# A change to a kernel

A Trainium2 kernel in raw Bass. Each change is traced through the code before it is run; then its result is given, and at the end why.

## The inputs

From the reference program:

~~~python
D_MODEL = 1024
BATCH = 1
SEQ = 512
DEPTH = 1
EPS = 1e-6
A_HEADS = 4
A_DK = 48
A_DV = 96
A_LOWRANK = 16
A_GATE_TAU = 16.0
A_CHUNK = 64
B_HEADS = 6
B_HEAD_DIM = 64
IDX_HEADS = 4
IDX_DIM = 32
B_TOPK_MAX = 256
B_QBLOCK = 32
C_HEADS = 6
C_HEAD_DIM = 64
C_PATTERNS = ((128, 1), (512, 4), (2048, 16))
C_QBLOCK = 128
D_WIDTH = 384
D_BLOCKS = 8
D_CONV = 4
D_C = 8.0
REL_BUCKETS = 32
REL_MAX_DIST = 2048
N_SOFTMAX_HEADS = B_HEADS + C_HEADS
N_BRANCH = 4
BRANCH_WIDTH = 384
MOE_GROUPS = 4
MOE_EXPERTS_PER_GROUP = 4
N_EXPERTS = MOE_GROUPS * MOE_EXPERTS_PER_GROUP
MOE_TOPK = 2
MOE_HIDDEN = 512
IN_SPLITS = (A_HEADS * A_DK, A_HEADS * A_DK, A_HEADS * A_DV, A_HEADS * A_DV, A_LOWRANK,
             B_HEADS * B_HEAD_DIM, B_HEADS * B_HEAD_DIM, B_HEADS * B_HEAD_DIM,
             IDX_HEADS * IDX_DIM, IDX_DIM, IDX_HEADS,
             C_HEADS * C_HEAD_DIM, C_HEADS * C_HEAD_DIM, C_HEADS * C_HEAD_DIM,
             D_WIDTH, D_WIDTH)
IN_TOTAL = sum(IN_SPLITS)
~~~

The reference program's inputs, by name, type and shape:

~~~text
x: float32 [1, 512, 1024]
w_in: float32 [1, 1024, 4404]
a_w2: float32 [1, 16, 192]
a_b2: float32 [1, 192]
a_gain: float32 [1, 384]
conv_w: float32 [1, 4, 384]
conv_b: float32 [1, 384]
lru_wr: float32 [1, 8, 48, 48]
lru_br: float32 [1, 384]
lru_wi: float32 [1, 8, 48, 48]
lru_bi: float32 [1, 384]
lru_lambda: float32 [1, 384]
w_gate: float32 [1, 4, 1024, 1024]
b_gate: float32 [1, 4, 1024]
w_branch: float32 [1, 4, 384, 1024]
w_out: float32 [1, 1024, 1024]
rel_bias: float32 [32, 12]
norm1: float32 [1, 1024]
norm2: float32 [1, 1024]
norm_f: float32 [1024]
moe_wrg: float32 [1, 1024, 4]
moe_brg: float32 [1, 4]
moe_wre: float32 [1, 1024, 16]
moe_bre: float32 [1, 16]
moe_wg: float32 [1, 16, 1024, 512]
moe_wu: float32 [1, 16, 1024, 512]
moe_wd: float32 [1, 16, 512, 1024]
~~~

## The kernel

This version passes the check below. Parts that the changes do not touch are left out, as marked.

~~~python
import math
from contextlib import ExitStack
import numpy as np
import concourse.bass as bass
from concourse import mybir
F32 = mybir.dt.float32
F16 = mybir.dt.float16
U32 = mybir.dt.uint32
I32 = mybir.dt.int32
ALU = mybir.AluOpType
ACT = mybir.ActivationFunctionType
AX = mybir.AxisListType
P = 128
T = 512
NT = T // P
D = 1024
KD = D // P
EPS = 1e-6
A_HEADS, A_DK, A_DV, A_RANK, A_TAU, A_CHUNK = 4, 48, 96, 16, 16.0, 64
NCH = T // A_CHUNK
HEADS, HD = 6, 64
IDX_HEADS, IDX_DIM = 4, 32
TOPK = 128
PATTERNS = ((128, 1), (512, 4), (2048, 16))
W = 384
KW = W // P
LRU_BLOCKS = 8
LRU_C = 8.0
BUCKETS, MAX_DIST = 32, 2048
NBR = 4
GROUPS, EPG = 4, 4
NE = GROUPS * EPG
HID = 512
KH = HID // P
CAP = 96
CHUNK = 2048
WSCALE = 64.0
HSCALE = 1.0 / 16
W16 = 1024.0
LAST = 2
AHEAD = 4
FIRST = 5
LOOK = 5
WARM = 12
NEAR = 2
SPLIT_AT = (1, 2, 3, 5, 6)
NOWHERE = 65536
SKEW = 16
STEP = P // SKEW
BIG = -1e30
TAKEN = -3e38
GELU_C = math.sqrt(2.0 / math.pi)
SPLITS = (("aq", 192), ("ak", 192), ("av", 384), ("ag", 384), ("alr", 16), ("bq", 384), ("bk", 384), ("bv", 384),
# ... lines 54 to 59 left out
PROJ = (("iq", "T"), ("ik", "ik"), ("aq0", "pack"), ("dx", "T"), ("dy", "T"), ("aqk", "pad"), ("av", "R"),
        ("ag", "R"), ("bq", "T"), ("bk", "T"), ("bv", "R"), ("cq", "T"), ("ck", "T"), ("cv", "R"))
WIDTH = dict(SPLITS)
CHUNKS, CEND = [], {}
# ... lines 64 to 72 left out
EARLY_M = 2
# ... lines 74 to 85 left out
NC_ = len(CHUNKS)
CS, CW, CLEN = 4, 5, KD * P
MAIN = (("iq", 1), ("ik", 1), ("aq0", 1), ("dx", 3), ("dy", 3), ("aqk", 3), ("av", 3),
        ("ag", 3), ("bq", 3), ("bk", 3), ("bv", 3), ("cq", 3), ("ck", 3), ("cv", 3), ("oTa", 3),
        ("early", NBR * EARLY_M), ("oTc", 3), ("oTb", 3), ("gate", NBR * (KD - EARLY_M)), ("hgT", 8), ("x2T", 8))
MEND = {}
# ... lines 92 to 109 left out
STEPS = []
# ... lines 111 to 115 left out
ROUTED = NE - LAST
_at = STEPS.index(("u", ROUTED, 0))
STEPS[_at:_at + 4] = STEPS[_at + 2:_at + 4] + STEPS[_at:_at + 2]
WHOLE = [kind == "d" and e % 2 == 1 for kind, e, _ in STEPS]
CUT = [c for c in range(len(STEPS)) if not WHOLE[c]]
def steps_to(kind, e):
    return STEPS.index((kind, e, 1)) + 1
def rel_bucket(dist):
    exact = BUCKETS // 2
    if dist < exact:
        return dist
    big = exact + int(np.float32(np.log(np.float32(dist) / np.float32(exact)) / np.float32(math.log(MAX_DIST / exact))
                                 * np.float32(BUCKETS - exact)))
    return min(big, BUCKETS - 1)
NCST = 3 * P + 20
# ... lines 131 to 159 left out
def build(nc, d, out):
    ctx = ExitStack()
    with ctx:
        sems = {}
        def S(name):
            if name not in sems:
                sems[name] = ctx.enter_context(nc.semaphore(name))
            return sems[name]
        arena = ctx.enter_context(nc.sbuf_tensor("arena", [P, 49292], F32))
        def view(at, *shape):
            n = int(np.prod(shape))
            v = arena[:, at:at + n]
            if len(shape) == 2:
                v = v.rearrange("p (a b) -> p a b", b=shape[1])
            elif len(shape) == 3:
                v = v.rearrange("p (a b c) -> p a b c", b=shape[1], c=shape[2])
            return v
# ... lines 177 to 181 left out
        XS = 13312
# ... lines 183 to 187 left out
        QKB = 17408
        bd = view(QKB, 2, KW, W)
        bqT, bkT = view(QKB, KW, T), view(QKB + 1536, KW, T)
        CVR = 20480
# ... lines 192 to 194 left out
        AR = 26624
        aqT, akT, av, ag = view(AR, 2, T), view(AR + 1024, 2, T), view(AR + 2048, NT, W), view(AR + 3584, NT, W)
        DR = 31744
# ... lines 198 to 201 left out
        OT = (DR + 1548, AR, AR + 1536, 36364)
# ... lines 203 to 208 left out
        GR = 40076
# ... lines 210 to 225 left out
        EW = [24576, 36864]
# ... lines 227 to 232 left out
        STAGE = [17408, 24576, 29696, 44172, 46220, 26624, 33292, 35340, 4096, 6144, 15360, 11264]
        SPLIT = [(40076, 41100), (42124, 43148), (37388, 38412), (0, 1024), (2048, 3072), (28672, 31744)]
        EARLY, READY = 5, 10
        NS, NW = len(STAGE), len(SPLIT)
        SLOT = [*range(READY), *range(FIRST), READY, *range(FIRST, READY - 2), READY + 1]
        for _c in range(len(SLOT), len(STEPS)):
            SLOT.append(SLOT[_c - NS])
        def landed(c):
            return 16 * SLOT[:c + 1].count(SLOT[c])
        def slot_free(c):
            last = max((i for i in range(c) if SLOT[i] == SLOT[c]), default=None)
            if last is None:
                return None
            return ("chunk_used", last + 1) if WHOLE[last] else ("split_done", CUT.index(last) + 1)
# ... lines 247 to 264 left out
        def sb(name, shape):
            return ctx.enter_context(nc.sbuf_tensor(name, shape, F32))
        cst = sb("cst", [P, NCST])
        tokid, lower = cst[:, 3 * P:3 * P + 4], cst[:, 3 * P + 4:3 * P + 20]
        cst16 = ctx.enter_context(nc.sbuf_tensor("cst16", [P, 2 * P], F16))
# ... lines 270 to 274 left out
        NROW = 74
# ... lines 276 to 304 left out
        sel16 = ctx.enter_context(nc.sbuf_tensor("sel16", [P, NT, NE], F16))
        selj = sb("selj", [P, 2, NT, NE])
        rank = ctx.enter_context(nc.sbuf_tensor("rank", [P, NT, NE], F16))
        total = sb("total", [P, 2])
        wsel = sb("wsel", [P, 2, NT])
        told = ctx.enter_context(nc.sbuf_tensor("told", [P, NT, 5, NE], F16))
        slotv = sb("slotv", [P, 3, NE])
        slotw = sb("slotw", [P, LAST])
        row_of = ctx.enter_context(nc.sbuf_tensor("row_of", [P, NE], U32))
        token_of = ctx.enter_context(nc.sbuf_tensor("token_of", [P, NE], U32))
        fits = ctx.enter_context(nc.sbuf_tensor("fits", [1, 1], I32))
        ps = [ctx.enter_context(nc.psum_tensor(f"bank{i}", [P, 512], F32)) for i in range(8)]
# ... lines 317 to 320 left out
        def y_bank(e):
            return ps[0:2] if e == NE - 1 else ps[4:6]
        MIXW = 20 + 1 + 1
        block = ctx.enter_context(nc.Block())
        def onehot_views(t):
            return (onehot[:, t, :].rearrange("p (c e) -> p c e", e=NE), slots.rearrange("p (c e) -> p c e", e=NE),
                    rank[:, t, :].unsqueeze(1).to_broadcast([P, P, NE]))
        def landed_count(c):
            return 16 * sum({"branch": 2, "pack": 3}.get(CHUNKS[j][0], 1) for j in range(c % CS, c + 1, CS))
        PACK0 = KD * 2 * A_DK
        def pad_columns(half_):
            return half_.rearrange("p (k a c) -> p k a c", a=2, c=64)
        def split_views(c, halves):
            kind, _, _, width = CHUNKS[c]
            dst, src = halves[c % CW], cstage[c % CS]
            if kind == "ik":
                return (dst.rearrange("p (k h c) -> p k h c", h=IDX_HEADS, c=IDX_DIM),
                        src[:, 0:KD * width].rearrange("p (k c) -> p k c", c=width).unsqueeze(2)
                        .to_broadcast([P, KD, IDX_HEADS, width]))
            if kind in ("pad", "pack"):
                return (dst.rearrange("p (a c) -> p a c", c=64)[:, :, 64 - A_DK:64],
                        src[:, 0:KD * width].rearrange("p (a c) -> p a c", c=A_DK))
            n = 2 * KW * P if kind == "branch" else KD * width
            return dst[:, 0:n], src[:, 0:n]
        def packed_views(c, halves):
            dst, src = pad_columns(halves[c % CW]), cstage[c % CS]
            iw0 = PACK0 + KD * A_RANK
            return ((dst[:, :, 0, 0:A_RANK], src[:, PACK0:iw0].rearrange("p (k n) -> p k n", n=A_RANK)),
                    (dst[:, :, 1, 0:IDX_HEADS], src[:, iw0:iw0 + KD * IDX_HEADS].rearrange("p (k n) -> p k n", n=IDX_HEADS)))
        @block.sync
        def _(sp_):
# ... lines 352 to 363 left out
                    return
                src = d["w_gate"][0, name] if kind == "gate" else d[name][0]
                if kind == "pack":
                    at = PACK0
                    for n, w in (("alr", A_RANK), ("iw", IDX_HEADS)):
                        sp_.dma_start(slot[:, at:at + KD * w].rearrange("p (k n) -> p k n", n=w),
                                      src.rearrange("(k p) n -> p k n", p=P)[:, :, COL0[n]:COL0[n] + w]).then_inc(landed, 16)
                        at += KD * w
                sp_.dma_start(slot[:, 0:KD * width].rearrange("p (k n) -> p k n", n=width),
                              src.rearrange("(k p) n -> p k n", p=P)[:, :, col:col + width]).then_inc(landed, 16)
            def stage_load(c):
                kind, e, hf = STEPS[c]
                k = 2 if kind == "d" else 4
                src = d["moe_w" + kind][0, e][k * P * hf:k * P * (hf + 1), :]
                src = src.rearrange("(k p) n -> p k n", k=k) if kind == "d" else src.rearrange("(p k) n -> p k n", k=k)
                sp_.dma_start(stage[c].rearrange("p (k n) -> p k n", k=k), src).then_inc(S(f"stage_landed{SLOT[c]}"), 16)
            for c in range(NC_):
                if c == CEND["early"] + 9:
                    sp_.wait_ge(S("o_done"), 2 * NT)
                    sp_.dma_start(hres, d["x"][0].rearrange("(t p) n -> p t n", p=P)).then_inc(S("xres_landed"), 16)
                    for e in range(EARLY):
                        stage_load(e)
                if CEND["cv"] + AHEAD <= c < CEND["cv"] + 2 * AHEAD:
                    i = c - CEND["cv"] - AHEAD
                    nothing = bass.AP(d["c_tab"].tensor, d["c_tab"].offset + (BUCKETS + 2) * (T + P), [(0, 2 * P), (1, D)])
                    sp_.dma_start(y_rows[2 * P * i:2 * P * (i + 1), :], nothing).then_inc(S(f"tokens_in{i}"), 16)
                mixer_load(c)
            sp_.wait_ge(S("merge_done"), 4 * KD)
            for c in range(EARLY, READY - 2):
                stage_load(c)
            for c in range(READY, READY + FIRST):
                sp_.wait_ge(S("split_done"), slot_free(c)[1])
                stage_load(c)
                if c == READY + FIRST - 2:
                    sp_.wait_ge(S("out_full"), KD)
                    for j in (READY - 2, READY - 1):
                        stage_load(j)
            for t in range(NT):
                sp_.wait_ge(S("x2_ready"), t + 1)
                sp_.dma_start(x2_rows[t * P:(t + 1) * P, :], xs[:, t, :]).then_inc(S("x2_stored"), 16)
            sp_.wait_ge(S("path_known"), 1)
            fit = sp_.value_load(fits[:, :], min_val=0, max_val=1)
            with sp_.If(fit):
                for c in range(READY + FIRST, len(STEPS)):
                    if slot_free(c):
                        sp_.wait_ge(S(slot_free(c)[0]), slot_free(c)[1])
                    elif c == READY + FIRST:
                        sp_.wait_ge(S("x2_stored"), 16 * NT)
                    else:
                        sp_.wait_ge(S("token_full"), 2)
                    stage_load(c)
                for i in range(2):
                    sp_.wait_ge(S(f"y_stored{i}"), 16 * (ROUTED // 2))
                for t in range(NT):
                    c = len(STEPS) - NS + t
                    if WHOLE[c]:
                        sp_.wait_ge(S("chunk_used"), c + 1)
                    else:
                        sp_.wait_ge(S("split_done"), CUT.index(c) + 1)
                    sp_.dma_start(yg[t], y_rows.rearrange("(j t p) n -> t p j n", j=2, p=P)[t]
                                  ).then_inc(S(f"tokens_in{t}"), 16)
            with sp_.Else():
                for i in range(READY):
                    sp_.wait_ge(S(f"stage_landed{i}"), 32 if i < FIRST else 16)
                sp_.wait_ge(S("split_done"), FIRST)
                for e in range(NE):
                    if e >= 2:
                        sp_.wait_ge(S("e_used"), e - 1)
                    s = e % 2
                    for w, name in ((wg, "moe_wg"), (wu, "moe_wu"), (wd, "moe_wd")):
                        sp_.dma_start(w[s], d[name][0, e].rearrange("(k p) n -> p k n", p=P)
                                      ).then_inc(S(f"e_landed{s}"), 16)
            for t in range(NT):
                sp_.wait_ge(S("y_done"), t + 1)
                sp_.dma_start(out[0, t * P:(t + 1) * P, :], onorm[:, t, :]).then_inc(S("stored"), 16)
            sp_.wait_ge(S("stored"), 16 * NT)
        @block.gpsimd
        def _(pool):
            pool.dma_start(cst[:, :], d["c_sq"]).then_inc(S("cst_landed"), 16)
            pool.memset(rows[:, :], 0.0).then_inc(S("pool_step"), 1)
            pool.dma_start(btab, d["c_tab"][0:BUCKETS + 2, :]).then_inc(S("btab_landed"), 16)
            pool.dma_start(relb[0:BUCKETS, :], d["rel_bias"]).then_inc(S("btab_landed"), 16)
            pool.dma_start(relb[BUCKETS:BUCKETS + 2, :], d["c_sel"]).then_inc(S("btab_landed"), 16)
            pool.memset(bd, 0.0).then_inc(S("pool_step"), 1)
            pool.memset(wa2[:, :], 0.0).then_inc(S("pool_step"), 1)
            pool.wait_ge(S("pool_step"), 3)
            bw = W // LRU_BLOCKS
            for m, name in enumerate(("lru_wr", "lru_wi")):
                for n in range(LRU_BLOCKS):
                    r = n * bw
                    while r < (n + 1) * bw:
                        e = min((n + 1) * bw, (r // P + 1) * P)
                        pool.dma_start(bd[r % P:r % P + e - r, m, r // P, n * bw:(n + 1) * bw],
                                       d[name][0, n, r - n * bw:e - n * bw, :]).then_inc(S("mixw_landed"), 16)
                        r = e
            pool.dma_start(wa2[:, :].rearrange("p (h c) -> p h c", c=64)[:, :, 64 - A_DK:64],
                           d["a_w2"][0].rearrange("r (h c) -> r h c", c=A_DK)).then_inc(S("mixw_landed"), 16)
            pool.dma_start(gain[:, :], d["a_gain"][0:1, :].to_broadcast([P, W])).then_inc(S("mixw_landed"), 16)
            pool.dma_start(wr[:, :, 0:GROUPS], d["moe_wrg"][0].rearrange("(k p) n -> p k n", p=P)
                           ).then_inc(S("wr_landed"), 16)
            pool.dma_start(wr[:, :, GROUPS:], d["moe_wre"][0].rearrange("(k p) n -> p k n", p=P)
                           ).then_inc(S("wr_landed"), 16)
            pool.dma_start(rbias[:, 0:GROUPS], d["moe_brg"][0:1, :].to_broadcast([P, GROUPS])).then_inc(S("wr_landed"), 16)
            pool.dma_start(rbias[:, GROUPS:], d["moe_bre"][0:1, :].to_broadcast([P, NE])).then_inc(S("wr_landed"), 16)
            pool.dma_start(cst16[:, :], d["c_half"]).then_inc(S("wr_landed"), 16)
            pool.wait_ge(S("bias_rows_ready"), 2)
            pool.dma_start(scratch[:, 0:SKEW, :], bias_rows.unsqueeze(1).to_broadcast([2 * HEADS, SKEW, T + P])
                           ).then_inc(S("scratch_stored"), 16)
            pool.wait_ge(S("scratch_stored"), 16)
            pool.wait_ge(S("attm_ready"), 2 * NT)
            for br in range(2):
                h0 = HEADS * (1 - br)
                for r in range(STEP):
                    toeplitz = bass.AP(scratch.tensor, scratch.offset + h0 * P * (T + P) + P - 1 - r,
                                       [(T + P - STEP, SKEW), (P * (T + P), HEADS), (1, T)])
                    pool.dma_start(bias[r:P:STEP, h0:h0 + HEADS, :], toeplitz).then_inc(S(f"bias_landed{br}"), 16)
            pool.wait_ge(S("o_done"), 2 * NT)
            pool.dma_start(gain2, d["norm2"][0:1, :].to_broadcast([P, D])).then_inc(S("gain2_landed"), 16)
            pool.wait_ge(S("merge_done"), NBR * EARLY_M)
            pool.dma_start(slots, d["c_slots"].to_broadcast([P, P * NE])).then_inc(S("gain2_landed"), 16)
            pool.wait_ge(S("x2_ready"), NT)
            pool.memset(xg, 0.0).then_inc(S("xg_clear"), 1)
            pool.wait_ge(S("x2_stored"), 16 * NT)
            pool.wait_ge(S("path_known"), 1)
            fit = pool.value_load(fits[:, :], min_val=0, max_val=1)
            with pool.If(fit):
                for n in range(ROUTED + 3):
                    if n == 4:
                        for t in range(NT):
                            pool.wait_ge(S(f"tokens_in{t}"), 32)
                        pool.dma_start(tok_iota, d["c_tab"][BUCKETS + 4:BUCKETS + 5, 0:T].to_broadcast([P, T])
# ... lines 495 to 516 left out
        def _(act):
            state = {"main": 0, "step": 0, "chunk": 0}
            def link(ins):
                state["step"] += 1
                ins.then_inc(S("act_step"), 1)
                act.wait_ge(S("act_step"), state["step"])
            def drain_main(fn):
                n = state["main"]
                act.wait_ge(S("main_full"), n + 1)
                fn(main[n % 2]).then_inc(S("main_empty"), 1)
                state["main"] = n + 1
            def csplit(c):
                kind, name, col, width = CHUNKS[c]
                act.wait_ge(S(f"c_landed{c % CS}"), landed_count(c))
                if c >= CW:
                    act.wait_ge(S(USED[c - CW][0]), USED[c - CW][1])
                if kind == "pack":
                    for views in packed_views(c, c_hi):
                        act.activation(*views, ACT.Copy, scale=WSCALE).then_inc(S("pack_hi"), 1)
                act.activation(*split_views(c, c_hi), ACT.Copy, scale=WSCALE).then_inc(S("c_hi_done"), 1)
# ... lines 537 to 539 left out
            def square(t):
                act.wait_ge(S(f"tokens_in{t}"), 16)
                act.activation(view(CVR + D * t, D), xs[:, t, :], ACT.Square,
                               accum_out=stat[:, 0, t:t + 1]).then_inc(S("ss_ready"), 1)
            def root(g):
                act.wait_ge(S("ss_ready"), g + 1)
                act.wait_ge(S("ss_dve"), g + 1)
                act.activation(stat[:, 2, 2 * g:2 * g + 2], stat[:, 0, 2 * g:2 * g + 2], ACT.Sqrt, scale=1.0 / D, bias=eps[:, 0:1]
                               ).then_inc(S("rms_ready"), 1)
# ... lines 549 to 569 left out
            def hi_main(dst, **kw):
                n = state["main"]
                act.wait_ge(S("main_full"), n + 1)
                act.activation(dst, main[n % 2][:, :], ACT.Copy, **kw).then_inc(S("main_hi"), 1)
                state["main"] = n + 1
            def tile_out(dst, scale=1.0, rows_=P, n=T):
                c = state["chunk"]
                if c + AHEAD < NC_:
                    csplit(c + AHEAD)
                state["chunk"] = c + 1
                kind = CHUNKS[c][0]
                drain_main(lambda b: act.activation(dst, b[0:rows_, 0:n] if kind != "R" else
                                                    b[:, :].rearrange("p (t c) -> p t c", c=P), ACT.Copy, scale=scale / WSCALE))
            def group_T(dst, scale=1.0):
                for c in range(KW):
                    tile_out(dst[:, c, :], scale)
            def group_R(dst):
                for c in range(KW):
                    tile_out(dst[:, :, c * P:(c + 1) * P])
# ... lines 589 to 680 left out
            def probs(n):
                i = (n // HEADS) % NT
                nk = (i + 1) * P
                act.wait_ge(S("lg_ready"), n + 1)
                if n >= 3:
                    act.wait_ge(S("pT_full"), n - 2)
                if n >= 2 * HEADS and n % HEADS == 0:
                    act.wait_ge(S("rl_ready"), n // HEADS - 1)
                act.activation(pr[n % 3][:, 0:nk], lg[n % 3][:, 0:nk], ACT.Exp, bias=nmx[:, n % 4:n % 4 + 1],
                               accum_out=lsum[:, (n // HEADS) % 2, n % HEADS:n % HEADS + 1]).then_inc(S("p_ready"), 1)
            def ptrans(n):
                i = (n // HEADS) % NT
                nk = (i + 1) * P
                act.wait_ge(S("pT_full"), n + 1)
                if n >= 2:
                    act.wait_ge(S("pT_used"), n - 1)
                act.activation(pT[:, n % 2, 0:nk], aux[n % 2][:, 0:nk], ACT.Copy).then_inc(S("pT_ready"), 1)
            def early_gate(g):
                col = half[:, 8 * (g % NBR) + g // NBR:8 * (g % NBR) + g // NBR + 1]
                drain_main(lambda b: act.activation(gate_early[g], b[:, :], ACT.Tanh, scale=0.5 / WSCALE, bias=col))
                csplit(state["chunk"] + AHEAD)
                state["chunk"] += 1
# ... lines 703 to 714 left out
            def merged_hi(m):
                act.wait_ge(S("merge_done"), NBR * (m + 1))
                act.activation(mh[:, m, :], merged[:, m, :], ACT.Copy, scale=0.5 / WSCALE).then_inc(S("mh_done"), 1)
# ... lines 718 to 736 left out
            def split(c):
                i = CUT.index(c)
                act.wait_ge(S(f"stage_landed{SLOT[c]}"), landed(c))
                if i >= NW:
                    act.wait_ge(S("chunk_used"), CUT[i - NW] + 1)
                act.activation(w_hi[i % NW], stage[c], ACT.Copy, scale=WSCALE).then_inc(S("hi_done"), 1)
# ... lines 743 to 768 left out
            def load_nf(to):
                act.dma_start(to, d["norm_f"].rearrange("(a n) -> a n", a=1).to_broadcast([P, D])).then_inc(S("nf_landed"), 16)
            def ending():
                def rms(t):
                    act.wait_ge(S("ss_ready"), NT // 2 + t + 1)
                    act.activation(stat[:, 2, t:t + 1], stat[:, 0, t:t + 1], ACT.Sqrt, scale=1.0 / D, bias=eps[:, 0:1]
                                   ).then_inc(S("rms_ready"), 1)
                for t in range(NT):
                    act.wait_ge(S("moe_done"), t + 1)
                    act.activation(onorm[:, t, :], hres[:, t, :], ACT.Square, accum_out=stat[:, 0, t:t + 1]).then_inc(S("ss_ready"), 1)
                    rms(t)
            act.wait_ge(S("path_known"), 1)
            fit = act.value_load(fits[:, :], min_val=0, max_val=1)
            with act.If(fit):
                def x_hi(e):
                    for j in range(2):
                        act.wait_ge(S("xgT_full"), 2 * e + j + 1)
                        if e >= 1:
                            act.wait_ge(S("chunk_used"), steps_to("u", e - 1))
                        act.activation(xgT[0][:, 4 * j:4 * j + 4, :].rearrange("p a b -> p (a b)"), ps[6 + j][:, 0:4 * CAP],
                                       ACT.Copy).then_inc(S("xhi_done"), 1)
# ... lines 790 to 841 left out
        def _(pe):
            state = {"main": 0, "chunk": 0}
            def main_bank():
                n = state["main"]
                if n >= 2:
                    pe.wait_ge(S("main_empty"), n - 1)
                return main[n % 2]
            def main_full(ins):
                ins.then_inc(S("main_full"), 1)
                state["main"] += 1
            def products(outb, lhs, rhs, first, last_):
                pe.matmul(outb, lhs[0], rhs[0], start=first, stop=False, skip_group_check=True)
                pe.matmul(outb, lhs[0], rhs[1], start=False, stop=False, skip_group_check=True)
                return pe.matmul(outb, lhs[1], rhs[0], start=False, stop=last_, skip_group_check=True)
            def next_chunk():
                c = state["chunk"]
                pe.wait_ge(S("c_split"), c + 1)
                state["chunk"] = c + 1
                return c_hi[c % CW], c_lo[c % CW]
            def tile_T(rows_=P):
                w = [v[:, 0:KD * rows_].rearrange("p (k n) -> p k n", n=rows_) for v in next_chunk()]
                b = main_bank()
                for k in range(KD):
                    last = products(b[0:rows_, :], [v[:, k, :] for v in w], (xh[:, k, :], xl[:, k, :]), k == 0, k == KD - 1)
                main_full(last)
            def rows_tile(b, xs_, width, last_column=False):
                w = [v[:, 0:KD * width].rearrange("p (k n) -> p k n", n=width) for v in next_chunk()]
                for t in range(NT):
                    for k in range(KD):
                        if t == 0 and k == KD - 1 and last_column:
                            pe.wait_ge(S("ml_done"), KD)
                        last = products(b[:, t * width:(t + 1) * width], [v[:, k, t * P:(t + 1) * P] for v in xs_],
                                        [v[:, k, :] for v in w], k == 0, k == KD - 1)
                return last
            def tile_R(width=P):
                main_full(rows_tile(main_bank(), (xh, xl), width))
            def proj_t(n=KW):
                for _ in range(n):
                    tile_T()
            def proj_r():
                for _ in range(KW):
                    tile_R()
# ... lines 884 to 886 left out
            def scaled_transpose(k, t):
                return pe.matmul(ps[k][:, t * P:(t + 1) * P], xs[:, t, k * P:(k + 1) * P], diag[:, t, :], start=True, stop=True)
# ... lines 889 to 984 left out
            def gla_att(t):
                if t >= 1:
                    pe.wait_ge(S("attm_ready"), 2 * t)
                for h in range(A_HEADS):
                    r = slice(64 * (h % 2), 64 * (h % 2) + 64)
                    c0 = (h // 2) * P
                    last = pe.matmul(aux[h % 2][:, c0:c0 + P], kd[r, h // 2, t * P:(t + 1) * P],
                                     aqT[r, h // 2, t * P:(t + 1) * P], start=True, stop=True, skip_group_check=True)
                last.then_inc(S("att_full"), 1)
# ... lines 994 to 1020 left out
            def to_T(src):
                for c in range(KW):
                    b = main_bank()
                    for t in range(NT):
                        last = pe.transpose(b[:, t * P:(t + 1) * P], src[:, t, c * P:(c + 1) * P], ident)
                    main_full(last)
            pe.wait_ge(S("oa_ready"), 1)
            to_T(oA)
            def unit(n):
                br, i, h = n // (NT * HEADS), (n // HEADS) % NT, n % HEADS
                q, k, v = ((cqT, ckT, cv), (bqT, bkT, bv))[br]
                return br, i, h, q, k, v
            def logits(n):
                br, i, h, q, k, v = unit(n)
                if n >= 2:
                    pe.wait_ge(S("lg_read"), n - 1)
                r = slice(64 * (h % 2), 64 * (h % 2) + 64)
                pe.matmul(lgb[n % 2][:, 0:(i + 1) * P], q[r, h // 2, i * P:(i + 1) * P], k[r, h // 2, 0:(i + 1) * P],
                          start=True, stop=True).then_inc(S("lg_full"), 1)
            def transp(n):
                br, i, h, q, k, v = unit(n)
                pe.wait_ge(S("p_ready"), n + 1)
                if n >= 2:
                    pe.wait_ge(S("pT_ready"), n - 1)
                for b in range(i + 1):
                    last = pe.transpose(aux[n % 2][:, b * P:(b + 1) * P], pr[n % 3][:, b * P:(b + 1) * P], ident)
                last.then_inc(S("pT_full"), 1)
            def attend(n):
                br, i, h, q, k, v = unit(n)
                pe.wait_ge(S("pT_ready"), n + 1)
                g = n // HEADS
                if h == 0 and g >= 2:
                    pe.wait_ge(S("o_done"), g - 1)
                for b in range(i + 1):
                    last = pe.matmul(ps[6 + g % 2][:, h * HD:(h + 1) * HD], pT[:, n % 2, b * P:(b + 1) * P],
                                     v[:, b, h * HD:(h + 1) * HD], start=(b == 0), stop=(b == i), skip_group_check=True)
                last.then_inc(S("pT_used"), 1)
# ... lines 1058 to 1063 left out
            def early_gates(upto):
                while step["n"] < upto:
                    k = step["n"] % KD
                    if k == 0:
                        step["w"] = [v[:, 0:KD * P].rearrange("p (k n) -> p k n", n=P) for v in next_chunk()]
                        step["bank"] = main_bank()
                    last = products(step["bank"][:, :], [v[:, k, :] for v in step["w"]], (xh[:, k, :], xl[:, k, :]),
                                    k == 0, k == KD - 1)
                    if k == KD - 1:
                        main_full(last)
                    step["n"] += 1
# ... lines 1075 to 1131 left out
            for e in range(NEAR):
                for t in range(NT):
                    last = pe.matmul(ps[7][:, 2 * e:2 * e + 2], onehot_near[:, t, :, e], told[:, t, 0:2, e],
                                     start=(t == 0), stop=(t == NT - 1))
            last.then_inc(S("token_full"), 1)
            pe.wait_ge(S("path_known"), 1)
            fit = pe.value_load(fits[:, :], min_val=0, max_val=1)
            with pe.If(fit):
                def all_tokens():
                    pe.wait_ge(S("onehot_ready"), 2 + NT)
                    for e in range(NE):
                        for t in range(NT):
                            last = pe.matmul(ps[4][:, 5 * e:5 * e + 5], onehot[:, t, :].rearrange("p (c e) -> p e c", e=NE)[:, e, :],
                                             told[:, t, :, e], start=(t == 0), stop=(t == NT - 1))
                    last.then_inc(S("token_full"), 1)
                def x_transposes(e):
                    pe.wait_ge(S("xg_landed"), 16 * (e + 1))
                    if e == 0:
                        pe.wait_ge(S("token_read"), 1)
                    else:
                        pe.wait_ge(S("xlo_done"), 2 * e)
                    for j in range(2):
                        for k in range(4):
                            last = pe.transpose(ps[6 + j][:, k * CAP:(k + 1) * CAP], xg[0:CAP, 4 * P * j + k:4 * P * (j + 1):4],
                                                ident[0:CAP, 0:CAP])
                        last.then_inc(S("xgT_full"), 1)
# ... lines 1158 to 1208 left out
                def put_back(t, i):
                    for j in range(2):
                        for part in range(2):
                            last = pe.matmul(sum_bank[t][j][:, :], onehot_T[i][0:CAP, t * P:(t + 1) * P],
                                             y16[(ROUTED + i) % 2][part][0:CAP, 512 * j:512 * (j + 1)],
                                             start=(i == 0 and part == 0), stop=(i == LAST - 1 and part == 1), skip_group_check=True)
                    return last
# ... lines 1216 to 1260 left out
        def _(dve):
            state = {"chain": "dve_step", "step": 0, "sig": {}, "chunk": 0, "main_hi": 0, "bank": 0}
            def link(ins):
                state["step"] += 1
                ins.then_inc(S(state["chain"]), 1)
                dve.wait_ge(S(state["chain"]), state["step"])
            def new_chain(name, sig):
                state.update(chain=name, step=0, sig=dict(sig))
            def sig(name, ins):
                n = state["sig"][name] = state["sig"].get(name, 0) + 1
                ins.then_inc(S(name), 1)
                dve.wait_ge(S(name), n)
            def tell(name, ins):
                state["sig"][name] = state["sig"].get(name, 0) + 1
                ins.then_inc(S(name), 1)
            ts, tt, stt = dve.tensor_scalar, dve.tensor_tensor, dve.scalar_tensor_tensor
            def flat(v):
                s = v.shape
                if len(s) == 3:
                    return v.rearrange("p a b -> p (a b)")
                return v
# ... lines 1282 to 1312 left out
            def lo_main(lo, hi, scale=1.0):
                n = state["main_hi"] = state["main_hi"] + 1
                dve.wait_ge(S("main_hi"), n)
                ins = stt(lo, main[state["bank"] % 2][:, :], scale, hi, ALU.mult, ALU.subtract)
                state["bank"] += 1
                ins.then_inc(S("main_empty"), 1)
            dve.wait_ge(S("cst_landed"), 16)
            for g in range(2):
# ... lines 1321 to 1330 left out
                for t in (2 * g, 2 * g + 1):
                    sig("diag_ready", ts(diag[:, t, :], ident, stat[:, 3, t:t + 1], None, ALU.mult))
            advance(1)
            for k in range(KD):
# ... lines 1335 to 1338 left out
            sig("cols_ready", dve.tensor_copy(cols[:, :], ps[6][:, 0:NROW]))
            link(ts(half[:, 0:32], c_bgate, 0.5, None, ALU.mult))
            sig("cols_ready", ts(half[:, 32:38], cols[:, 63:69], 0.5, None, ALU.mult))
            link(ts(sp[:, 0, :], c_lam, -1.0, None, ALU.mult))
            sig("lam_abs", tt(sp[:, 0, :], sp[:, 0, :], c_lam, ALU.min))
            dve.wait_ge(S("bias_mm"), 1)
# ... lines 1345 to 1347 left out
            e_, z_, z2, pl = sp[:, 1, :], sp[:, 2, :], sp[:, 3, :], sp[:, 4, :]
            link(ts(z_, e_, 2.0, None, ALU.add))
            link(dve.reciprocal(z_, z_))
            link(tt(z_, z_, e_, ALU.mult))
            link(tt(z2, z_, z_, ALU.mult))
            link(ts(pl, z2, 1.0 / 19, 1.0 / 17, ALU.mult, ALU.add))
            for o in (15, 13, 11, 9, 7, 5, 3, 1):
                link(tt(pl, pl, z2, ALU.mult))
                link(ts(pl, pl, 1.0 / o, None, ALU.add))
            link(tt(pl, pl, z_, ALU.mult))
            link(ts(sp[:, 5, :], c_lam, -1.0, 0.0, ALU.mult, ALU.max))
            link(stt(sp[:, 6, :], pl, 2.0, sp[:, 5, :], ALU.mult, ALU.add))
            link(ts(sp[:, 0, :], sp[:, 6, :], -LRU_C / 2, None, ALU.mult))
            sig("sp_ready", ts(sp[:, 7, :], sp[:, 6, :], LRU_C / 4, None, ALU.mult))
            advance(CEND["dx"] + AHEAD - 1)
            dve.wait_ge(S("iw_T"), 1)
# ... lines 1364 to 1366 left out
            for c in range(KW):
                link(ts(xc[:, c, :], dxp[:, c, 3:3 + T], c_convw[:, 9 + c:10 + c], c_convb[:, c:c + 1], ALU.mult, ALU.add))
                for j in range(3):
                    ins = stt(xc[:, c, :], dxp[:, c, j:j + T], c_convw[:, 3 * j + c:3 * j + c + 1], xc[:, c, :], ALU.mult, ALU.add)
# ... lines 1371 to 1375 left out
            for i in range(1, NT):
                nk = (i + 1) * P
                for h in range(IDX_HEADS):
                    dve.wait_ge(S("rel_ready"), n + 1)
                    w1 = iw[:, i, h:h + 1]
                    if h == 0:
                        ins = ts(sel[i], rel[:, n % 2, 0:nk], w1, None, ALU.mult)
                    else:
                        ins = stt(sel[i], rel[:, n % 2, 0:nk], w1, sel[i], ALU.mult, ALU.add)
# ... lines 1385 to 1387 left out
            def take_best(i):
                link(dve.max(out=m8[:, :], in_=sel[i]))
                link(dve.match_replace(out=sel[i], in_to_replace=m8[:, :], in_values=sel[i], imm_value=TAKEN))
            def mask_rest(i):
                link(ts(sel[i], sel[i], -2e38, BIG, ALU.is_gt, ALU.mult))
            def topk(i, upto):
                for r in range(TOPK // 8):
                    if r % 3 == 2:
                        advance(min(upto, state["chunk"] + 1))
                    take_best(i)
                mask_rest(i)
# ... lines 1399 to 1411 left out
            for i in range(2):
                sig("zb_ready", ts(zb[:, i, :], ps[6 + i][:, :], c_b2[:, i:i + 1], None, ALU.add))
            link(ts(flat(na), flat(zb), -1.0, None, ALU.mult))
            sig("gla_na", tt(flat(na), flat(na), flat(zb), ALU.min))
            advance(CEND["av"] + AHEAD)
# ... lines 1417 to 1420 left out
            dve.wait_ge(S("y2_ready"), 1)
            link(ts(flat(sq_), flat(sq_), 0.044715, 1.0, ALU.mult, ALU.add))
            sig("gelu_in", tt(flat(sq_), flat(sq_), flat(dyT), ALU.mult))
            b4 = flat(b16).rearrange("p (n c) -> p n c", c=A_CHUNK)
# ... lines 1425 to 1489 left out
            def finish(g):
                br, i = g // NT, g % NT
                dve.wait_ge(S("p_ready"), (g + 1) * HEADS)
                sig("rl_ready", dve.reciprocal(rl[:, g % 2, :], lsum[:, g % 2, :]))
                dve.wait_ge(S("pT_used"), (g + 1) * HEADS)
                if g == 0:
                    dve.wait_ge(S("main_empty"), MEND["oTa"])
                tell("o_done", tt(oR[0 if br else 1][:, i, :].rearrange("p (h c) -> p h c", c=HD),
                                 ps[6 + g % 2][:, 0:W].rearrange("p (h c) -> p h c", c=HD),
                                 rl[:, g % 2, :].unsqueeze(2).to_broadcast([P, HEADS, HD]), ALU.mult))
# ... lines 1500 to 1513 left out
            def merged_lo(m):
                dve.wait_ge(S("mh_done"), m + 1)
                sig("ml_done", stt(ml[:, m, :], merged[:, m, :], 0.5 / WSCALE, mh[:, m, :], ALU.mult, ALU.subtract))
            for n in range(NBR * KD):
                m, b_ = n // NBR, n % NBR
                early = m < EARLY_M
                if n < NBR * KD - 2:
                    advance(PAIR0[m, b_ - b_ % 2] + (0 if early else b_ % 2) + AHEAD + 1)
                dve.wait_ge(S("br_full"), n + 1)
                if not early:
                    dve.wait_ge(S("main_empty"), MEND["oTb"] + n - NBR * EARLY_M + 1)
                g_ = gate_early[n] if early else gate_t[:, n % 2, :]
                if b_ == 0:
                    sig("merge_done", stt(merged[:, m, :], g_, 1.0, aux[n % 2][:, :], ALU.add, ALU.mult))
                else:
                    link(stt(gterm, g_, 1.0, aux[n % 2][:, :], ALU.add, ALU.mult))
                    sig("merge_done", tt(merged[:, m, :], merged[:, m, :], gterm, ALU.add))
                if b_ == 2 and m:
                    merged_lo(m - 1)
            merged_lo(KD - 1)
            dve.wait_ge(S("xres_landed"), 16)
            def split(c):
                i = CUT.index(c)
                dve.wait_ge(S("hi_done"), i + 1)
                tell("split_done", stt(w_lo[i % NW], stage[c], WSCALE, w_hi[i % NW], ALU.mult, ALU.subtract))
            dve.wait_ge(S("gain2_landed"), 32)
            link(dve.tensor_copy(told[:, :, 0, :], tokid.unsqueeze(2).to_broadcast([P, NT, NE])))
            link(dve.memset(told[:, :, 1, :], 1.0))
            for m in range(KD):
                advance(CEND["merge"] + m + AHEAD)
                if m - 1 in SPLIT_AT:
                    split(SPLIT_AT.index(m - 1))
                dve.wait_ge(S("out_full"), m + 1)
                h_ = hres[:, :, m * P:(m + 1) * P]
                sig("h_done", stt(h_, lgb[m % 2][:, :].rearrange("p (t c) -> p t c", c=P), 1.0 / WSCALE, h_, ALU.mult, ALU.add))
                tell("hg_ready", tt(hg[:, :, m * P:(m + 1) * P], h_,
                                   gain2[:, m * P:(m + 1) * P].unsqueeze(1).to_broadcast([P, NT, P]), ALU.mult))
            dve.wait_ge(S("ssq_ready"), NT * KD)
            sig("ms_ready", dve.tensor_reduce(stat[:, 0, :], ssq[:, :, :], axis=AX.X, op=ALU.add))
            dve.wait_ge(S("rms_ready"), 3)
            sig("rstd2_ready", dve.reciprocal(stat[:, 3, :], stat[:, 2, :]))
            dve.wait_ge(S("hgT_used"), KD)
            nr = GROUPS + NE
            v = rlog[:, :, :].rearrange("p t (g e) -> p (t g) e", e=EPG)
            wide = [P, NT * (GROUPS + 1), EPG, EPG]
            other, own = v.unsqueeze(2).to_broadcast(wide), v.unsqueeze(3).to_broadcast(wide)
            ahead, tied = (beat[:, j, :, :].rearrange("p n (i j) -> p n i j", j=EPG) for j in range(2))
            link(tt(rlog[:, :, :], ps[6][:, 0:NT * nr].rearrange("p (t n) -> p t n", n=nr),
                    stat[:, 3, :].unsqueeze(2).to_broadcast([P, NT, nr]), ALU.mult))
            link(tt(rlog[:, :, :], rlog[:, :, :], rbias[:, :].unsqueeze(1).to_broadcast([P, NT, nr]), ALU.add))
            link(tt(tied, other, own, ALU.is_ge))
            link(tt(ahead, other, own, ALU.is_gt))
            link(tt(tied, tied, lower.rearrange("p (i j) -> p i j", j=EPG).unsqueeze(1).to_broadcast(wide), ALU.mult))
            link(tt(ahead, ahead, tied, ALU.max))
            link(dve.tensor_reduce(place[:, 0, :, :, :].rearrange("p t g e -> p (t g) e"), ahead, axis=AX.X, op=ALU.add))
            link(ts(place[:, 1, :, :, :], place[:, 0, :, :, :], 0.5, None, ALU.is_lt))
            link(ts(place[:, 2, :, :, :], place[:, 0, :, :, :], 1.5, None, ALU.is_lt))
            group = place[:, 1, :, 0, :].unsqueeze(3).to_broadcast([P, NT, GROUPS, EPG])
            sig("sel_ready", tt(sel16[:, :, :].rearrange("p t (g e) -> p t g e", e=EPG), place[:, 2, :, 1:, :], group, ALU.mult))
            gl, elog = rlog[:, :, 0:GROUPS], rlog[:, :, GROUPS:]
            def R(i):
                return rt[:, i, :, :]
            def R1(i, j=0):
                return rt[:, i, :, j:j + 1]
            link(dve.tensor_reduce(R1(0), gl, axis=AX.X, op=ALU.max))
            sig("rt_sub", tt(R(1), gl, R1(0).to_broadcast([P, NT, GROUPS]), ALU.subtract))
            dve.wait_ge(S("rank_full"), 1)
            link(dve.tensor_reduce(total[:, 0:1], ps[5][:, NT * NE:(NT + 1) * NE], axis=AX.X, op=ALU.max))
            sig("path_known", ts(fits[:, :], total[0:1, 0:1], float(CAP), None, ALU.is_le))
            link(stt(flat(rank[:, :, :]), ps[5][:, 0:NT * NE], 1.0, flat(sel16[:, :, :]), ALU.add, ALU.mult))
            link(ts(rank[:, :, :], rank[:, :, :], -1.0, None, ALU.add))
            sig("onehot_ready", tt(onehot_near, slots.rearrange("p (c e) -> p c e", e=NE)[:, :, 0:NEAR].unsqueeze(1)
                                   .to_broadcast([P, NT, P, NEAR]),
                                   rank[:, :, 0:NEAR].unsqueeze(2).to_broadcast([P, NT, P, NEAR]), ALU.is_equal))
            link(tt(selj[:, 0, :, :].rearrange("p t (g e) -> p t g e", e=EPG), place[:, 1, :, 1:, :], group, ALU.mult))
            link(tt(selj[:, 1, :, :], sel16[:, :, :], selj[:, 0, :, :], ALU.subtract))
            for j in range(2):
                link(tt(etop[:, j, :, :], elog, selj[:, j, :, :], ALU.mult))
                link(dve.tensor_reduce(R1(7, j), etop[:, j, :, :], axis=AX.X, op=ALU.add))
            sig("rt_diff", tt(R1(8), R1(7, 1), R1(7, 0), ALU.subtract))
            dve.wait_ge(S("token_full"), 1)
            near = ps[7][0:CAP, 0:2 * NEAR].rearrange("p (e a) -> p a e", a=2)
            link(ts(slotv[0:CAP, 0, 0:NEAR], near[:, 1, :], -float(NOWHERE), float(NOWHERE), ALU.mult, ALU.add))
            link(tt(slotv[0:CAP, 1, 0:NEAR], slotv[0:CAP, 0, 0:NEAR], near[:, 0, :], ALU.add))
            sig("token_read", dve.tensor_copy(token_of[0:CAP, 0:NEAR], slotv[0:CAP, 1, 0:NEAR]))
            dve.wait_ge(S("x2_ready"), NT)
            for t in range(NT):
                tell("onehot_ready", tt(*onehot_views(t), ALU.is_equal))
            dve.wait_ge(S("rt_exp"), 2)
            link(dve.tensor_reduce(R1(11), R(2), axis=AX.X, op=ALU.add))
            link(dve.reciprocal(R1(11), R1(11)))
            link(ts(R1(12), R1(9), 1.0, None, ALU.add))
            link(dve.reciprocal(R1(12), R1(12)))
            w1, w2 = wsel[:, 0, :].unsqueeze(2), wsel[:, 1, :].unsqueeze(2)
            link(tt(w1, R1(12), R1(11), ALU.mult))
            link(tt(w2, w1, R1(9), ALU.mult))
            def ending(add_experts, nf):
                def normed(t):
                    dve.wait_ge(S("rms_ready"), 4 + t)
                    link(dve.reciprocal(stat[:, 3, t:t + 1], stat[:, 2, t:t + 1]))
                    if t == 0:
                        dve.wait_ge(S("nf_landed"), 16)
                    sig("y_done", stt(onorm[:, t, :], hres[:, t, :], stat[:, 3, t:t + 1], nf, ALU.mult, ALU.mult))
                for t in range(NT + 1):
                    if t < NT:
                        add_experts(t)
                    if t >= 1:
                        normed(t - 1)
            fit = dve.value_load(fits[:, :], min_val=0, max_val=1)
            before = dict(state["sig"])
            with dve.If(fit):
                new_chain("dve_step_body", before)
                def x_lo(e):
                    for j in range(2):
                        dve.wait_ge(S("xhi_done"), 2 * e + j + 1)
                        tell("xlo_done", tt(xgT[1][:, 4 * j:4 * j + 4, :].rearrange("p a b -> p (a b)"), ps[6 + j][:, 0:4 * CAP],
                                           xgT[0][:, 4 * j:4 * j + 4, :].rearrange("p a b -> p (a b)"), ALU.subtract))
                def h_lo(e):
                    dve.wait_ge(S("hhi_done"), e // 2 + 1)
                    tell("hlo_done", tt(hgT[1], hid, hgT[0], ALU.subtract))
                def add_rows(t):
                    dve.wait_ge(S(f"tokens_in{t}"), 48)
                    for j in range(2):
                        link(stt(hres[:, t, :], yg[t][:, j, :], wsel[:, j, t:t + 1], hres[:, t, :], ALU.mult, ALU.add))
                def y_lo(e):
                    for j in range(2):
                        dve.wait_ge(S("y_out"), 2 * e + j + 1)
                        tell("ylo_done", stt(y16[e % 2][1][0:CAP, 512 * j:512 * (j + 1)], y_bank(e)[j][0:CAP, :],
                                            slotw[0:CAP, e - ROUTED:e - ROUTED + 1], y16[e % 2][0][0:CAP, 512 * j:512 * (j + 1)],
                                            ALU.mult, ALU.subtract))
                def tell_lists():
                    link(dve.tensor_copy(told[:, :, 2, :], selj[:, 1, :, :]))
                    for j, w in enumerate((w1, w2)):
                        link(tt(selj[:, j, :, :], selj[:, j, :, :], w.to_broadcast([P, NT, NE]), ALU.mult))
                    link(tt(gates[:, :, :], selj[:, 0, :, :], selj[:, 1, :, :], ALU.add))
                    link(ts(gates[:, :, :], gates[:, :, :], W16, None, ALU.mult))
                    link(dve.tensor_copy(told[:, :, 3, :], gates[:, :, :]))
                    tell("onehot_ready", tt(told[:, :, 4, :], gates[:, :, :], told[:, :, 3, :], ALU.subtract))
                def all_slots():
                    dve.wait_ge(S("token_full"), 2)
                    got = ps[4][0:CAP, 0:5 * NE].rearrange("p (e a) -> p a e", a=5)
                    link(dve.tensor_copy(slotw[0:CAP, :], got[:, 3, ROUTED:]))
                    link(tt(slotw[0:CAP, :], slotw[0:CAP, :], got[:, 4, ROUTED:], ALU.add))
                    link(ts(slotw[0:CAP, :], slotw[0:CAP, :], 1.0 / (HSCALE * W16), None, ALU.mult))
                    for e in range(ROUTED, NE, 2):
                        link(ts(slotw[0:CAP, e - ROUTED:e - ROUTED + 1], slotw[0:CAP, e - ROUTED:e - ROUTED + 1], 1.0 / WSCALE, None, ALU.mult))
                    link(ts(slotv[0:CAP, 0, :], got[:, 1, :], -float(NOWHERE), float(NOWHERE), ALU.mult, ALU.add))
                    link(tt(slotv[0:CAP, 1, :], slotv[0:CAP, 0, :], got[:, 0, :], ALU.add))
                    link(dve.tensor_copy(token_of[0:CAP, NEAR:], slotv[0:CAP, 1, NEAR:]))
                    link(stt(slotv[0:CAP, 2, :], got[:, 2, :], float(T), slotv[0:CAP, 1, :], ALU.mult, ALU.add))
                    sig("token_read", dve.tensor_copy(row_of[0:CAP, :], slotv[0:CAP, 2, :]))
                x_lo(0)
                for c, (kind, e, hf) in enumerate(STEPS):
# ... lines 1667 to 1687 left out
                    if c == 4 * NE // 2:
                        dve.wait_ge(S("gain2_landed"), 48)
                        for i in range(LAST):
                            tell("onehot_ready", ts(onehot_T[i][0:CAP, :], tok_iota[0:CAP, :], slotv[0:CAP, 1, ROUTED + i:ROUTED + i + 1], None, ALU.is_equal))
                    if c >= len(STEPS) - NT:
                        add_rows(c - len(STEPS) + NT)
                def add_last(t):
                    dve.wait_ge(S("sum_full"), t + 1)
                    for j in range(2):
                        h_ = hres[:, t, 512 * j:512 * (j + 1)]
                        ins = tt(h_, sum_bank[t][j][:, :], h_, ALU.add)
                        if j == 0:
                            link(ins)
                    sig("moe_done", ins)
                ending(add_last, nf)
            with dve.Else():
# ... lines 1704 to 1706 left out
                link(tt(gates[:, :, :], selj[:, 0, :, :], selj[:, 1, :, :], ALU.add))
                link(ts(gates[:, :, :], gates[:, :, :], 0.5, None, ALU.mult))
                n = y = 0
                for e in range(NE):
# ... lines 1711 to 1717 left out
                    for t in range(NT):
                        for hf in range(2):
# ... lines 1720 to 1722 left out
                            y += 1
                ending(lambda t: sig("moe_done", ts(total[:, 1:2], total[:, 0:1], 1.0, None, ALU.mult)), nf_dense)
_INS = ["x", "w_in", "a_w2", "a_b2", "a_gain", "conv_w", "conv_b", "lru_wr", "lru_br", "lru_wi", "lru_bi", "lru_lambda",
        "w_gate", "b_gate", "w_branch", "w_out", "rel_bias", "norm1", "norm2", "norm_f", "moe_wrg", "moe_brg",
        "moe_wre", "moe_bre", "moe_wg", "moe_wu", "moe_wd"]
def kernel(**inputs):
# ... lines 1729 to 1734 left out
    for name, a in given.items():
        arrays[f"in_{name}"] = a
        d[name] = nc.dram_tensor(f"in_{name}", a.shape, mybir.dt.from_np(a.dtype), kind="ExternalInput").ap()
    d["bias_scratch"] = nc.dram_tensor("bias_scratch", (2 * HEADS, P, T + P), F32, kind="Internal").ap()
    d["x2_rows"] = nc.dram_tensor("x2_rows", (T, D), F32, kind="Internal").ap()
    d["y_rows"] = nc.dram_tensor("y_rows", (2 * T, D), F32, kind="Internal").ap()
    out = nc.dram_tensor("out_0", (1, T, D), F32, kind="ExternalOutput").ap()
# ... lines 1742 to 1745 left out
~~~

## The check

Each version is built for the chip and then run in the instruction-level simulator with its race detector on. The run must end, and the outputs must be finite and agree with the reference within bounds. A version can fail by a data race, a semaphore race, a deadlock, NaN or inf, wrong values, a read of memory that it has not written, or a refusal by the build. The simulator fills memory that was never written with NaN and refuses most reads of bytes that still belong to an earlier tile. The race detector takes semaphore waits and drains, with what follows from them, as order. Queue order serves between TensorE's matmuls and transposes, except in the row-tile case below; on another engine it does not order a compute instruction's write after an earlier compute instruction's read, whatever the distance. It also counts as data races, when nothing orders them, two engines on one PSUM bank and 32-partition quadrant, reads included; two matmuls from different row tiles of one tiling mode into one bank and quadrant; and two Pool instructions in which different Q7 cores both read or both write the same 16 partitions, the cores being counted from each operand's start partition. A wait on an engine's compute instruction covers its earlier compute instructions. Most reads of SBUF or PSUM bytes last written under another tensor's name are refused, padding included.

## Change 1, to the kernel above

~~~diff
--- before.py
+++ after.py
@@ -426,6 +426,7 @@
                 for i in range(READY):
                     sp_.wait_ge(S(f"stage_landed{i}"), 32 if i < FIRST else 16)
                 sp_.wait_ge(S("split_done"), FIRST)
+                sp_.wait_ge(S("token_full"), 1)
                 for e in range(NE):
                     if e >= 2:
                         sp_.wait_ge(S("e_used"), e - 1)
@@ -1579,7 +1580,7 @@
             sig("rt_sub", tt(R(1), gl, R1(0).to_broadcast([P, NT, GROUPS]), ALU.subtract))
             dve.wait_ge(S("rank_full"), 1)
             link(dve.tensor_reduce(total[:, 0:1], ps[5][:, NT * NE:(NT + 1) * NE], axis=AX.X, op=ALU.max))
-            sig("path_known", ts(fits[:, :], total[0:1, 0:1], float(CAP), None, ALU.is_le))
+            sig("path_known", ts(fits[:, :], total[0:1, 0:1], 10.0, None, ALU.is_le))
             link(stt(flat(rank[:, :, :]), ps[5][:, 0:NT * NE], 1.0, flat(sel16[:, :, :]), ALU.add, ALU.mult))
             link(ts(rank[:, :, :], rank[:, :, :], -1.0, None, ALU.add))
             sig("onehot_ready", tt(onehot_near, slots.rearrange("p (c e) -> p c e", e=NE)[:, :, 0:NEAR].unsqueeze(1)
~~~

### Trace

1. The diff in order:
 - Hunk 1, sync `Else` branch: adds `sp_.wait_ge(S("token_full"), 1)` after `split_done` and before the sixteen experts' dense loads, three each, into `wg`, `wu`, `wd`. It only touches the semaphore.
 - Hunk 2, DVE: the compare producing `fits` uses 10.0 in place of `float(CAP)` = 96.0. Operands `fits[:, :]` ([1,1] int32) and `total[0:1, 0:1]` stay the same, as does `path_known`.

2. What does `fits` become? `sel16` is `place < 1.5` times the winning group, so each token selects 2 experts: 512 * 2 = 1024 picks. Over 16 experts the mean is 64, so the largest count is at least 64. `total` takes the maximum over `ps[5][:, 64:80]`, the 16 counts. 64 <= 10 is false, so `fits` = 0 on every input. All engines' `value_load` returns 0 and every engine takes its `Else`. Bounds `min_val=0, max_val=1` hold. An immediate of 10.0 is as legal as 96.0.

3. Does the dense branch change the mathematics? It applies all 16 experts with `gates` from `selj[:, 0] + selj[:, 1]`, zero for unselected experts. Capacity drops nothing in either branch, since the routed branch ran only with counts up to 96. Both compute the same sum; DVE's inner lines are not printed.

4. Can the new wait hang? `token_full` rises at PE's `last.then_inc(S("token_full"), 1)` after the `NEAR` loop, before PE's `pe.value_load`. It needs `onehot_near` and `told`, made by DVE before its own `If`. Neither needs `e_landed`, which only the later sync loads raise. Value 1 is reached without the sync `Else`. The second increment is in `all_tokens`, inside PE's `If`, not run now; the wait asks for 1, so no cycle arises.

5. Other waits in the sync `Else`: `SLOT` gives slots 0 to 4 to chunks 0..4 and again 10..14, so they reach 32; slots 5 to 9 hold chunks 5..9, so they reach 16. Chunks 15 and up load only inside `If`. `split_done` reaches 5 from the five `SPLIT_AT` entries (m = 2, 3, 4, 6, 7) before routing. All are met.

6. Dense buffers: `EW = [24576, 36864]` and three weights of 4096 words give 24576..36864 and 36864..49152, inside 49292. For e = 0 and 1 no `e_used` wait applies; e = 2 waits for 1, and e = 15 waits for 14. Do these writes meet late readers? `onehot_near` is written after `path_known`, and PE then reads it. Without hunk 1 the DMA could start earlier than both. `token_full` = 1 follows the matmuls, hence also the DVE write they waited for. That pair is closed wherever `onehot_near` lies.

7. After `token_full`, DVE still reads `slots` and writes `onehot[:, t, :]` for t = 0..3, unconditionally. Could either lie in 24576..49152? The `If` path loads chunk 19 into `STAGE[11]` = 11264..13312 only after `token_full` 2, which suggests that `onehot` or `slots` lies there, below 24576. The views themselves are left out, so this remains open rather than shown. If `slots` lay high, the e = 1 load would race.

8. `pool.memset(xg, 0.0)` runs after `x2_ready` and before Pool's `If`; sync does not wait for `xg_clear`. The address of `xg` is also left out. `xs` at 13312..17408 lies below `EW`, so x2 stores in flight do not meet the weight loads.

9. Semaphore counts at the tail: DVE's Python counters advance while tracing the `If`; the restart in `Else` falls on left-out lines, with `before = dict(state["sig"])` saved for it. In `ending`, ACT waits `moe_done` t + 1, then raises `ss_ready` and `rms_ready`; DVE waits `rms_ready` 4 + t and signals `y_done`. At t = 0 that is 4, at t = 3 it is 7, matching three earlier `rms_ready` increments. `normed(t - 1)` follows `moe_done` of t, so no cycle forms. Sync waits `y_done` 1 to 4 and stores each tile.

10. Weighing: the threshold certainly forces the dense branch, which remains a full computation. The riskiest access is the e = 0 and e = 1 weight DMA over 24576..49152 beside late routing work; the line that closes the `onehot_near` and PE part is the added `token_full` wait. A data race with `slots` or `xg` is the remaining possibility, and no printed line establishes it. The forecast is a pass, with a race as the runner-up.

Verdict before the run: it passes the check (chance of passing: 66 in 100).

### Result

The version passed the check.

## Why change 1 passed

A near version failed with a data race:

~~~text
RaceCondition: Single-core race (core 0)
WRITE(arena) without proper synchronization with prior op READ(arena) which is PE instruction #4123, but this WRITE is only synchronized with PE instructions through #4122. The current op is SDMA packets on HWDGE queue of SP (qSPDynamicHW) engines 0,1,2,3,4,5,6,7,8,9,10,11,12,13,14,15 (#141 on engine 0).
Prior Instruction I-7110 :  PE Matmult wait:S[onehot_ready]>=1 out=[dt.float32@bank7_set:[[512, 128], [1, 2]]] in=[dt.float16@told_set:[[320, 128], [16, 2]], dt.float16@arena_set+78872:[[98584, 128], [2, 128]]] start_tensor_calc=True stop_tensor_calc=False tile_size=(128, 128) tile_position=(0, 0) 
[cut]
~~~

From that version to this one:

~~~diff
--- before.py
+++ after.py
@@ -427,4 +427,5 @@
                     sp_.wait_ge(S(f"stage_landed{i}"), 32 if i < FIRST else 16)
                 sp_.wait_ge(S("split_done"), FIRST)
+                sp_.wait_ge(S("token_full"), 1)
                 for e in range(NE):
                     if e >= 2:
~~~

The weak place is the start of the sync engine's `Else` branch. Its waits there, `stage_landed…` and `split_done`, and the wait for `path_known` before the branch, do not cover the PE matmuls that read `onehot_near`.

The message places that read at fp16 element 78872 of `arena`. The row pitch of 98584 is 2 * 49292, so this is word 39436. With `EW = [24576, 36864]` and three weights of 4096 words per slot, it lies in the second slot, 36864 to 49152. The write was therefore likely an e = 1 load, which waits for no `e_used`. The named pair is this DMA and PE #4123, the t = 0, e = 0 matmul into bank 7. The DMA was ordered only through #4122, likely by way of `rank_full` and `path_known`.

`sp_.wait_ge(S("token_full"), 1)` closes the gap. The last `NEAR` matmul raises it, and a wait on an engine's compute instruction covers its earlier compute instructions. PE had waited for `onehot_ready`, so the DVE write of `onehot_near` is covered too. The deciding rule is the check's own; the Trainium skill's DMA page adds that semaphore waits happen on the issuing sequencer before dispatch, so the wait holds back the loads that follow it.

The parent kernel has the same gap in its `Else`; it passed the check, likely because the routed branch was the one taken (which branch it took is not shown).

The trace in hindsight. The forecast was right. Step 6 decided it: it saw that without the wait the loads could start before both the `onehot_near` write and its PE read, and that `token_full` = 1 covers both. It did not know the address, which the message now gives.



Steps 7 and 8 left the addresses of `onehot`, `slots` and `xg` open because those views are not printed; step 7's placement below 24576 was a guess. The pass settles that the race detector found no unordered pair there, but not where the views lie. Steps 3 and 9 rested partly on the unprinted dense DVE lines; the pass settles those for the checker. The chip was not run.

To carry over. When a kernel takes a fallback branch whose DMAs reuse an arena, check that the issuing engine waits for the last reader of each scratch view beneath them; the wait on the flag that picks the branch does not cover work issued after that flag.
